# A change to a kernel

A Trainium2 kernel in Tile. Each change is traced through the code before it is run; then its result is given, and at the end why.

## The inputs

From the reference program:

~~~python
D_MODEL = 1024
BATCH = 1
SEQ = 512
DEPTH = 1
PLE_DIM = 256
EPS = 1e-6
GLA_HEADS = 4
GLA_DK = D_MODEL // 2 // GLA_HEADS
GLA_DV = D_MODEL // GLA_HEADS
GLA_RANK = 16
GLA_TAU = 16.0
GLA_CHUNK = 64
GLA_QK_W = GLA_HEADS * GLA_DK
GLA_V_W = GLA_HEADS * GLA_DV
ATT_GROUPS = ((128, 1), (512, 4), (2048, 16))
ATT_HEADS_PER_GROUP = 4
ATT_HEAD_DIM = 128
N_ATT_GROUPS = len(ATT_GROUPS)
N_ATT_HEADS = N_ATT_GROUPS * ATT_HEADS_PER_GROUP
ATT_W = ATT_HEADS_PER_GROUP * ATT_HEAD_DIM
ATT_BLOCK = 128
REL_BUCKETS = 32
REL_MAX_DIST = 2048
D_FF = 4 * D_MODEL
NEG_INF = -1e30
SPLIT_SIZES = (GLA_QK_W, GLA_QK_W, GLA_V_W, GLA_V_W, GLA_RANK,
               N_ATT_GROUPS * 3 * ATT_W, 2 * D_MODEL)
IN_COLS = sum(SPLIT_SIZES)
kernel_name = "hybrid_gla_dilated_attn_gated_block"
_drawn_inputs = setup_inputs
def setup_inputs(seed: int = 0) -> dict:
    key = jax.random.key(seed)
    ks = jax.random.split(key, 20)
    def nrm(k, shape, scale):
        return jax.random.normal(k, shape, jnp.float32) * scale
    return {
        "x": nrm(ks[0], (BATCH, SEQ, D_MODEL), 1.0),
        "p": nrm(ks[1], (DEPTH, BATCH, SEQ, PLE_DIM), 1.0),
        "ln1": 1.0 + nrm(ks[2], (DEPTH, D_MODEL), 0.02),
        "w_in": nrm(ks[3], (DEPTH, D_MODEL, IN_COLS), D_MODEL ** -0.5),
        "w_a2": nrm(ks[4], (DEPTH, GLA_RANK, GLA_QK_W), GLA_RANK ** -0.5),
        "b_a": nrm(ks[5], (DEPTH, GLA_QK_W), 0.1),
        "gla_gn": 1.0 + nrm(ks[6], (DEPTH, GLA_V_W), 0.02),
        "w_o_gla": nrm(ks[7], (DEPTH, GLA_V_W, D_MODEL), GLA_V_W ** -0.5),
        "w_o_attn": nrm(ks[8], (DEPTH, ATT_W, D_MODEL), ATT_W ** -0.5),
        "w_out": nrm(ks[9], (DEPTH, D_MODEL, D_MODEL), D_MODEL ** -0.5),
        "ln2": 1.0 + nrm(ks[10], (DEPTH, D_MODEL), 0.02),
        "w_mlp1": nrm(ks[11], (DEPTH, D_MODEL, D_FF), D_MODEL ** -0.5),
        "w_mlp2": nrm(ks[12], (DEPTH, D_FF, D_MODEL), D_FF ** -0.5),
        "ln3": 1.0 + nrm(ks[13], (DEPTH, D_MODEL), 0.02),
        "w_pp": nrm(ks[14], (DEPTH, PLE_DIM, D_MODEL), PLE_DIM ** -0.5),
        "w_pg": nrm(ks[15], (DEPTH, D_MODEL, D_MODEL), D_MODEL ** -0.5),
        "rel_bias": nrm(ks[16], (REL_BUCKETS, N_ATT_HEADS), 0.5),
        "ln_f": 1.0 + nrm(ks[17], (D_MODEL,), 0.02),
    }
def setup_inputs(seed=0):
    import zlib
    import numpy as np
    out = dict(_drawn_inputs(seed))
    spreads = {}
    factors = {'ln1': 4.029,
     'b_a': 3.896,
     'gla_gn': 8.0,
     'ln2': 12.282,
     'ln3': 200.0,
     'ln_f': 23.689,
     'rel_bias': 2.988,
     'p': 8.0,
     'w_pp': 8.0,
     'w_pg': 8.0}
    for name, (base, spread) in spreads.items():
        noise = np.random.default_rng([zlib.crc32(name.encode()), seed]).standard_normal(out[name].shape)
        drawn = base * np.exp(spread * noise) if base else spread * noise
        out[name] = __import__('jax').numpy.asarray(drawn.astype(out[name].dtype))
    for name, factor in factors.items():
        out[name] = (out[name] * factor).astype(out[name].dtype)
    return out
~~~

## The kernel

This version passes the check below. Parts that the changes do not touch are left out, as marked.

~~~python
import math
from contextlib import ExitStack
import numpy as np
import concourse.bass as bass
import concourse.tile as tile
from concourse import mybir
from concourse._compat import with_exitstack
F32 = mybir.dt.float32
F32R = mybir.dt.float32r
I32 = mybir.dt.int32
AF = mybir.ActivationFunctionType
OP = mybir.AluOpType
AX = mybir.AxisListType
PSUM = bass.MemoryType.PSUM
DRAM = bass.MemoryType.DRAM
P = 128
T = 512
D = 1024
KC = D // P
EPS = 1e-6
NEG = -1e30
HD_SCALE = 128 ** -0.5
NS = 3
# ... lines 24 to 30 stand in the diff
def weight_units():
    u = []
    def fm(name, src, col, n, row=0):
        for j in range(n):
            u.append((f"{name}.{j}", "fm", src, row, col + j * P))
    def tm(name, src, col):
        for i in range(4):
            u.append((f"{name}.{i}", "tm", src, i * 2 * P, col))
    fm("q0", "w_in", att_col(0, 0), 4)
    u = u[NS:]
# ... lines 41 to 61 stand in the diff
    for i in range(2):
        quad(f"ga{i}", "w_in", GATE + i * 512)
    fm("og", "w_o_gla", 0, 8)
    fm("wo", "w_out", 0, 8)
    for q in range(8):
        quad(f"m1q{q}", "w_mlp1", q * 512)
    for what, sub, c in MLP2:
        if what == "plain":
            for kk in range(4 * c, 4 * c + 4):
                u.append((f"m2s{sub}.{kk}", "tm", "w_mlp2", kk * 2 * P, sub * 512))
        else:
            quad(f"m2s{sub}c{c}", "w_mlp2", sub * 512, chunk=c)
    for j in range(2):
        u.append((f"pp{j}.0", "tm", "w_pp", 0, j * 512))
    for j in range(2):
        tm(f"pg{j}", "w_pg", j * 512)
    return u
UNITS = weight_units()
UNIT = {u[0]: i for i, u in enumerate(UNITS)}
STAGES = (("A11", "B11", "a"), ("S1", "T1", "c"), ("A22", "T4", "d"), ("S2", "T2", "a"), ("A12", "B21", "b"),
# ... lines 82 to 88 stand in the diff
        if kind not in QUADS:
# ... lines 90 to 104 stand in the diff
def block_kernel(ctx, tc, xT, ws, pT, wts, wha, wa2, vec, lnf, rel, onehot, ident_d, mask_d, out):
    nc = tc.nc
    V, S, TE, SY, GP = nc.vector, nc.scalar, nc.tensor, nc.sync, nc.gpsimd
    const = ctx.enter_context(tc.tile_pool(name="const", bufs=1))
    st = ctx.enter_context(tc.tile_pool(name="st", bufs=2))
    wst = ctx.enter_context(tc.tile_pool(name="wst", bufs=NRAW))
    wsp = ctx.enter_context(tc.tile_pool(name="wsp", bufs=1))
    ar = ctx.enter_context(tc.tile_pool(name="ar", bufs=NU))
    mm = ctx.enter_context(tc.tile_pool(name="mm", bufs=4, space=PSUM))
    sm = ctx.enter_context(tc.tile_pool(name="sm", bufs=4, space=PSUM))
    dr = ctx.enter_context(tc.tile_pool(name="dr", bufs=1, space=DRAM))
    ctx.enter_context(tc.manual_schedule())
    def u32(name="u"):
        return ar.tile([P, T], F32, tag="u", name=name)
    def u32r(name="ur"):
        return ar.tile([P, T], F32R, tag="u", name=name)
    def mmt():
        return mm.tile([P, T], F32, tag="mm", name="mmt")
    def smt():
        return sm.tile([P, T], F32, tag="sm", name="smt")
    side, later = [], []
    pace, since = [2048], [0]
    def step(columns=None):
        if later:
            later.pop(0)()
        since[0] += columns or pace[0]
        if side and since[0] >= pace[0]:
            since[0] = (since[0] - pace[0]) % pace[0]
            g = side.pop(0)
            if next(g, "end") != "end":
                side.insert(min(WAYS - 1, len(side)), g)
    def drain():
        while side or later:
            step()
    ready, raw = {}, {}
    done = [-4]
    def load(name):
        w = wst.tile([P, 1024], F32, tag="w", name="w")
        SY.dma_start(w, wts[UNIT[name]])
# ... lines 144 to 158 stand in the diff
            GP.dma_start(w, wts[UNIT[f"{q}.A21"]], accum_op=OP.add)
        elif what == "S4":
            w = raw[f"{q}.S4"] = raw[f"{q}.S2"]
            V.tensor_tensor(w, w, raw[f"{q}.A12"], op=OP.add)
    def split_weights(tag, i, bufs):
        t = wsp.tile([P, 1024 + PAD], F32R, tag=tag, name=tag, bufs=bufs)
        o = SHIFT if OPERANDS[i] not in UNIT or UNITS[UNIT[OPERANDS[i]]][1] in QUADS else 0
        return t[:, o:o + 1024]
    def fetch(upto):
        while done[0] < min(upto, len(OPERANDS) - 1):
            i = done[0] = done[0] + 1
            if i >= 0:
                w, hi = ready[OPERANDS[i]]
                lo = split_weights("lo", i, NW - 1)
                V.tensor_tensor(lo, w, hi.bitcast(F32), op=OP.subtract)
                ready[OPERANDS[i]] = (hi, lo)
            if 0 <= i + 1 < len(OPERANDS):
                w = raw[OPERANDS[i + 1]]
                hi = split_weights("hi", i + 1, NW)
                S.activation(hi, w, AF.Copy)
                ready[OPERANDS[i + 1]] = (w, hi)
            if 0 <= i + 2 < len(OPERANDS):
                sums(i + 2)
            if 0 <= i + 3 < len(OPERANDS):
                prepare(i + 3)
    def weight(name, ahead=NW - 3):
        fetch(OPERAND[name] + ahead)
        return ready[name]
    def run(mms, n=PIECE, shared=False):
# ... lines 188 to 194 stand in the diff
            res += [(ps, lh, rh, i == 0, False), (ps, lh, rl, False, False), (ps, ll, rh, False, i == n - 1)]
        return res
    def cols(t, c):
        return t[0][:, c], t[1][:, c]
    def fm(name, rhs, off=0, w=None, ps=None):
        w = w or weight(name)
        ps = ps or mmt()
        run(three(ps, [(cols(w, slice(off + i * P, off + (i + 1) * P)), rhs[i]) for i in range(len(rhs))]))
        return ps
    def tmaj(name, lhs, evac, cls=False, tts=range(4)):
        n = len(lhs) // 2
        for i in range(n):
            weight(f"{name}.{i}", 0)
        for tt in tts:
            tok = slice(tt, T, 4) if cls else slice(tt * P, (tt + 1) * P)
            ps = mmt()
            mms = three(ps, [(cols(lhs[k], tok), cols(ready[f"{name}.{k // 2}"], slice((k % 2) * 512, (k % 2 + 1) * 512)))
                             for k in range(len(lhs))])
            if tt < 3:
                run(mms)
            else:
                for i in range(n):
                    run(mms[6 * i:6 * i + 6])
                    fetch(OPERAND[f"{name}.{n - 1}"] + i + 1 + (NW - 2 - n if n < 4 else 0))
            evac(tt, ps)
    HT = T // 2
    def halves(t):
        return slice(t * HT, (t + 1) * HT)
    def strassen(name, xo, finish, tm=False, scale=1.0, extra=None, acc=None):
        bank, sums = {}, acc or {}
        def stage(op, xname, b):
            wh, wl = weight(f"{name}.{op}")
            fresh = b not in bank
            if fresh:
                bank[b] = mmt()
            mms = []
            for pr in range(4):
                xh, xl = xo(xname, pr)
                for n in range(2):
                    o = bank[b][:, halves(n)]
                    if tm:
                        c, r = slice(n * P, (n + 1) * P), slice(pr * 256, (pr + 1) * 256)
                        three = ((xh[:, c], wh[:, r]), (xl[:, c], wh[:, r]), (xh[:, c], wl[:, r]))
                    else:
                        c = slice((2 * pr + n) * P, (2 * pr + n + 1) * P)
                        three = ((wh[:, c], xh), (wh[:, c], xl), (wl[:, c], xh))
                    for i, (l, r) in enumerate(three):
                        mms.append((o, l, r, fresh and not mms, pr == 3 and i == 2))
            run(mms, shared=True)
        def begin(c, b):
            def go():
                if acc:
                    return add(c[0], sums[c], sums[c], bank[b])
                sums[c] = u32()
                S.activation(sums[c], bank[b], AF.Copy, scale=-scale if c[0] else scale)
            later.insert(0, go)
        def end(c, b):
            later.append(lambda: finish(*c, sums[c], bank[b]))
        for i, s in enumerate(STAGES):
            stage(*s)
            for c, b in BEGIN.get(i, ()):
                begin(c, b)
            for c, b in END.get(i, ()):
# ... lines 258 to 263 stand in the diff
        else:
            V.scalar_tensor_tensor(out=out, in0=ps, scalar=-scale if m else scale, in1=s, op0=OP.mult, op1=OP.add)
    def split_hi(x, col=None):
        hi = u32r()
        if col is None:
            S.activation(hi, x, AF.Copy)
        else:
            S.activation(hi, x, AF.Copy, scale=col)
        return hi
    def split_lo(x, hi, col=None):
        lo = u32r()
        if col is None:
            V.tensor_tensor(lo, x, hi.bitcast(F32), op=OP.subtract)
        else:
            V.scalar_tensor_tensor(out=lo, in0=x, scalar=col, in1=hi.bitcast(F32), op0=OP.mult, op1=OP.subtract)
        return hi, lo
    def split(x, col=None):
        return split_lo(x, split_hi(x, col), col)
    def split_later(x, res, j):
        def first():
            hi = split_hi(x)
            later.append(lambda: res.__setitem__(j, split_lo(x, hi)))
        later.append(first)
    def rsqrt(r, ms, n):
        v = st.tile([P, n], F32, tag=f"rv{n}", name="rv", bufs=4)
        V.tensor_scalar(v, ms, EPS, None, op0=OP.add)
        GP.tensor_tensor(r, v, mh[:, 0:n], op=OP.pow)
    def square(x):
        t = u32()
        S.activation(t, x, AF.Square, scale=1.0 / 32.0)
        return t
    def rms_tok(acc, squared=False):
        ps = smt()
# ... lines 297 to 299 left out
        if squared:
            V.tensor_scalar(r, ps[:, 0:4], EPS, None, op0=OP.add)
# ... lines 302 to 305 left out
    def rms_gen(acc, res, wait=0, gap=0, squared=False):
        for _ in range(wait):
            yield
        r = rms_tok(acc[0], squared)
        for _ in range(gap):
# ... lines 311 to 315 left out
        for _ in range(2 + gap):
# ... lines 317 to 347 left out
    for _ in range(NWARM):
# ... lines 349 to 355 left out
    for k in range(KC):
        x, ln = xr[k], wr[k][:, NS * P:NS * P + 1]
        hi, lo = u32r(), u32r()
        c = slice(0, NS * P)
        S.activation(hi[:, c], wr[k][:, c], AF.Copy)
        xh = split_hi(x, ln)
# ... lines 362 to 365 left out
        elif k > 1:
            V.tensor_tensor(acc, acc, sq, op=OP.add)
        sq = square(x)
        xh, xl = xsr[k]
        for i in range(NS):
            c = slice(i * P, (i + 1) * P)
            TE.matmul(q0ps[i], lhsT=hi[:, c], rhs=xh, start=k == 0, stop=False)
            TE.matmul(q0ps[i], lhsT=hi[:, c], rhs=xl, start=False, stop=False)
            TE.matmul(q0ps[i], lhsT=lo[:, c], rhs=xh, start=False, stop=k == KC - 1)
    V.tensor_tensor(acc, acc, sq, op=OP.add)
# ... lines 376 to 382 left out
    xn, xs, tx = [], [None] * KC, {}
    def renorm():
        for j in range(KC + 1):
# ... lines 386 to 390 left out
            if j:
                xs[j - 1] = split_lo(*xn[j - 1])
            yield
    def minus(o, a, b):
        V.scalar_tensor_tensor(out=o, in0=a, scalar=-1.0, in1=b, op0=OP.mult, op1=OP.subtract)
    def xsums():
        t1, t2, t3, t4 = ([u32(), u32()] for _ in range(4))
        def x(g, p, k, t):
            return xn[4 * g + 2 * p + k][0][:, halves(t)]
        def sums(f):
            for g in range(2):
                for p in range(2):
                    f(g, p, halves(p))
                yield
        def splits(name, ts):
            his = [split_hi(ts[0]), split_hi(ts[1])]
            yield
            for g in range(2):
                tx[name, g] = split_lo(ts[g], his[g])
            yield
        yield from sums(lambda g, p, o: V.tensor_tensor(t1[g][:, o], x(g, p, 0, 0), x(g, p, 0, 1), op=OP.subtract))
        yield from splits("T1", t1)
        yield from sums(lambda g, p, o: minus(t2[g][:, o], t1[g][:, o], x(g, p, 1, 1)))
        yield from sums(lambda g, p, o: minus(t4[g][:, o], t2[g][:, o], x(g, p, 1, 0)))
# ... lines 415 to 422 stand in the diff
    def setup():
        yield from rms_gen([acc], norm1)
        side.append(renorm())
        GP.dma_start(mask, mask_d)
        wa = u32()
        GP.dma_start(wa, wa2)
        ra = u32()
        V.memset(ra[0:33, 0:12], NEG)
        GP.dma_start(ra[0:32, 0:12], rel)
        ohs = []
        for o, w in ((0, W0), (W0, 2 * W12)):
            oh = u32()
            GP.dma_start(oh[0:33, 0:w], onehot[:, o:o + w])
            ohs.append(oh)
        yield
        pha = smt()
# ... lines 439 to 442 left out
        V.tensor_tensor(ha, pha, norm1[1], op=OP.mult)
# ... lines 444 to 447 left out
        V.scalar_tensor_tensor(out=wb, in0=wah.bitcast(F32), scalar=cv[:, C_LO + 1:C_LO + 2], in1=wa,
                               op0=OP.mult, op1=OP.add)
        zin.extend([wb, split(ha)])
        yield
        c_dram = dr.tile([4, WB], F32, name="c_dram")
        for g, (o, w) in enumerate(((0, W0), (W0, W12), (W0 + W12, W12))):
            pc = smt()
            oh = ohs[0] if g == 0 else ohs[1][:, (g - 1) * W12:g * W12]
            TE.matmul(pc[0:4, 0:w], lhsT=ra[0:33, 4 * g:4 * g + 4], rhs=oh[0:33, 0:w], start=True, stop=True)
            cs = u32()
            V.tensor_copy(cs[0:4, 0:w], pc[0:4, 0:w])
            GP.dma_start(c_dram[:, o:o + w], cs[0:4, 0:w])
            yield
        cb_dram = dr.tile([4, P, WB], F32, name="cb_dram")
        for h in range(4):
            GP.dma_start(cb_dram[h], c_dram[h:h + 1, :].to_broadcast([P, WB]))
        yield
        for h in range(4):
# ... lines 466 to 471 left out
            GP.dma_start(bt[:, 0:256], band(0, 256))
            for g in (0, 1):
                GP.dma_start(bt[:, 256 + g * P:256 + (g + 1) * P], band(W0 + g * W12, P))
# ... lines 475 to 479 left out
    def qk0_evac(ps, scale):
        o = u32()
        V.scalar_tensor_tensor(out=o, in0=ps, scalar=scale, in1=norm1[1], op0=OP.mult, op1=OP.mult)
        return o
    def qk_cls(name, scale):
        res = []
        for j in range(4):
            o, ps = u32(), fm(f"{name}.{j}", xs)
            S.activation(c3(o), cm(ps), AF.Copy, scale=scale)
            res.append(o)
        return res
    def heads(name, scale, cls=False):
        res = [u32() for _ in range(4)]
        def finish(m, t, s, ps):
            for n in range(2):
                o, a, b = res[2 * n + m], s[:, halves(n)], ps[:, halves(n)]
                if cls:
                    o, a, b = c3(o)[:, :, t * 64:(t + 1) * 64], cm(a), cm(b)
                else:
                    o = o[:, halves(t)]
# ... lines 500 to 528 stand in the diff
        q3 = prob.rearrange("p (a k) -> p a k", a=2)
        if n0:
            for a, s in ((0, n0), (1, 0)):
                V.tensor_tensor(q3[:, a, s:], p3[:, a, s:], bias[:, s:], op=OP.add)
                V.tensor_reduce(nm[:, col + a:col + a + 1], q3[:, a, s:], axis=AX.X, op=OP.max, negate=True)
        else:
            V.tensor_tensor(q3, p3, bias[:, None, :].to_broadcast([P, 2, 256]), op=OP.add)
            V.tensor_reduce(nm[:, col:col + 2], q3, axis=AX.X, op=OP.max, negate=True)
        def exps():
            for a, s in ((0, n0), (1, 0)):
                S.activation(q3[:, a, s:], q3[:, a, s:], AF.Exp, bias=nm[:, col + a:col + a + 1],
                             accum_out=sums[:, col + a:col + a + 1])
        later.append(exps)
# ... lines 542 to 545 left out
    def scores12():
        for h in range(4):
            pss = [smt() for _ in range(2)]
            for cp in range(2):
                for a in range(2):
                    c = slice((2 * cp + a) * P, (2 * cp + a + 1) * P)
                    o = pss[cp][:, a * 256:(a + 1) * 256]
                    TE.matmul(o[:, 0:P], lhsT=q1[h][:, c], rhs=k1[h][:, c], start=True, stop=True)
                    TE.matmul(o[:, P:256], lhsT=q2[h][:, c], rhs=k2[h][:, c], start=True, stop=True)
            for cp in range(2):
                yield
# ... lines 557 to 562 stand in the diff
            yield
        s_dram = dr.tile([8, T], F32, name="s_dram")
        GP.dma_start(s_dram.rearrange("r (m c) -> m r c", c=4), st12.rearrange("p s (h c) -> p (s h) c", c=4))
        s_row = u32()
        GP.dma_start(s_row[0:32, 0:P], s_dram.rearrange("r (b t) -> (r b) t", b=4))
        for _ in range(6):
            yield
        pst = smt()
# ... lines 571 to 573 left out
    def scores0():
        for h in range(4):
            pss = [smt() for _ in range(2)]
            for b in (1, 2, 3, 0):
                a, lo = b % 2, 0 if b else P
                TE.matmul(pss[b // 2][:, a * 256 + lo:a * 256 + 256], lhsT=q0[h][:, b * P:(b + 1) * P],
                          rhs=k0[h][:, (b - 1) * P + lo:(b + 1) * P], start=True, stop=True)
            for bp in range(2):
                yield
                pr = u32()
                softmax(pss[bp], P if bp == 0 else 0, bias0[h], st0[:, 0, :], st0[:, 1, :], h * 4 + bp * 2, pr)
                p0.append(pr)
    cn0 = const.tile([P, 16], F32, name="cn0")
    cc = const.tile([P, 4, 4], F32, name="cc")
    def weights():
# ... lines 589 to 592 left out
        V.tensor_tensor(e0, nmx, st0[:, 0, :], op=OP.subtract)
        V.tensor_tensor(e1, nmx, sn[:, 0, :], op=OP.subtract)
        S.activation(e0, e0, AF.Exp)
        S.activation(e1, e1, AF.Exp)
# ... lines 597 to 600 left out
        V.tensor_tensor(dn, dn, e2, op=OP.add)
        V.reciprocal(dn, dn)
        V.tensor_tensor(cn0, e0, dn, op=OP.mult)
        V.tensor_tensor(cn1, e1, dn, op=OP.mult)
        yield
        yield
        pct = smt()
# ... lines 608 to 611 left out
        k_dram = dr.tile([4, T], F32, name="k_dram")
        GP.dma_start(k_dram.rearrange("h (b t) -> (h b) t", b=4), ct[0:16, 0:P])
        GP.dma_start(cc, k_dram.rearrange("h (m c) -> m h c", c=4))
        for _ in range(4):
# ... lines 616 to 620 left out
    def pv(h):
# ... lines 622 to 654 left out
        S.activation(u0, pu, AF.Copy)
        pu = smt()
        for c in range(4):
            sb, a = sbs[2 + c // 2], c % 2
            o = pu[:, c * P:(c + 1) * P]
            TE.matmul(o, lhsT=v1[c][:, hs], rhs=sb[:, a * 256:a * 256 + P], start=True, stop=False)
            TE.matmul(o, lhsT=v2[c][:, hs], rhs=sb[:, a * 256 + P:a * 256 + 256], start=False, stop=True)
        yield
        V.tensor_tensor(cm(u0), c3(pu), cm(u0), op=OP.add)
        split_later(u0, oa, h)
    gb_ = []
    def decay():
        ts, las = [], []
        for h in range(4):
            pz = smt()
            c = slice(h * P, (h + 1) * P)
            for i, r in enumerate(zin[1]):
# ... lines 672 to 675 left out
            S.activation(t, pz, AF.Abs, bias=ba)
            V.tensor_scalar(la, pz, ba, 0.0, op0=OP.add, op1=OP.min)
# ... lines 678 to 680 left out
        for t in ts:
            S.activation(t, t, AF.Exp, scale=-1.0)
            yield
        for t in ts:
            S.activation(t, t, AF.Ln, bias=1.0)
            yield
        for t, la in zip(ts, las):
            V.tensor_tensor(la, la, t, op=OP.subtract)
            V.tensor_tensor_scan(t, rst, la, 0.0, op0=OP.mult, op1=OP.add)
            gb_.append(t)
            yield
    def v8(ap):
        return ap.rearrange("p (n c) -> p n c", c=64)
    og, ons_ = [None] * KC, [None] * 4
    def mm3(o, l, lc, r, start, stop):
        for i, (a, b) in enumerate(((0, 0), (0, 1), (1, 0))):
            TE.matmul(o, lhsT=l[a][:, lc], rhs=r[b], start=start and i == 0, stop=stop and i == 2)
    def gla(h):
        b, q, k = gb_[h], gq[h], gk[h]
        b8 = v8(b)
        e, ex, ea = u32(), u32(), u32()
        ex8, ea8 = v8(ex), v8(ea)
        S.activation(e, b, AF.Exp, scale=1.0 / 16.0)
        V.tensor_tensor(ex8[:, 0::2, :], b8[:, 0::2, 63:64].to_broadcast([P, 4, 64]), b8[:, 0::2, :],
                        op=OP.subtract)
        V.tensor_tensor(ea8[:, 1::2, :], b8[:, 1::2, 63:64].to_broadcast([P, 4, 64]), b8[:, 1::2, :],
                        op=OP.subtract)
        yield
# ... lines 709 to 711 left out
        V.tensor_tensor(q, q, e, op=OP.mult)
        for t8, n in ((ex8, 0), (ea8, 1)):
            S.activation(t8[:, n::2, :], t8[:, n::2, :], AF.Exp, scale=1.0 / 16.0)
            S.activation(t8[:, 1 - n::2, :], b8[:, 1 - n::2, :], AF.Exp, scale=-1.0 / 16.0)
# ... lines 716 to 719 left out
        V.tensor_tensor(kx, k, ex, op=OP.mult)
        V.tensor_tensor(k, k, ea, op=OP.mult)
        V.tensor_tensor(kp8[:, 0::2, :], v8(kx)[:, 0::2, :], dec[:, 1::2, None].to_broadcast([P, 4, 64]), op=OP.mult)
        V.tensor_copy(kp8[:, 1::2, :], v8(k)[:, 1::2, :])
        yield
        V.tensor_copy(qp8[:, 0::2, :], q8[:, 0::2, :])
        V.tensor_tensor(qp8[:, 1::2, :], q8[:, 1::2, :], dec[:, 0::2, None].to_broadcast([P, 4, 64]), op=OP.mult)
        V.tensor_tensor(dab, dec[:, 0::2], dec[:, 1::2], op=OP.mult)
# ... lines 728 to 734 stand in the diff
            TE.transpose(pk[:, p * P:(p + 1) * P], kp[:, p * P:(p + 1) * P], ident)
        yield
        kt = (u32r(), u32r())
        S.activation(kt[0][:, kc], pk[:, kc], AF.Copy)
        pa = smt()
        for p in range(4):
            TE.matmul(pa[:, p * P + 64:(p + 1) * P], lhsT=kx[:, p * P:(p + 1) * P],
# ... lines 742 to 747 left out
        V.tensor_tensor(kt[1][:, kc], pk[:, kc], kt[0][:, kc].bitcast(F32), op=OP.subtract)
        at3, pa3 = (t.rearrange("p (a b) -> p a b", a=4) for t in (at, pa))
        V.copy_predicated(at3[0:64, :, 0:64], mask[0:64, None, 0:64].to_broadcast([64, 4, 64]), pa3[0:64, :, 0:64])
        S.activation(at3[0:64, :, 64:P], pa3[0:64, :, 64:P], AF.Copy)
# ... lines 752 to 754 left out
        pu = smt()
        for p in range(2):
            mm3(pu[:, p * 256:(p + 1) * 256], kt, slice(p * P, (p + 1) * P), vh[p], True, True)
# ... lines 758 to 760 left out
        s = [None] + [u32() for _ in range(2)]
        s.append(s[1][:, 256:512])
        s[1], s[2] = s[1][:, 0:256], s[2][:, 0:256]
        ss = [None] + [u32r() for _ in range(3)]
        V.tensor_copy(s[1], pu[:, 0:256])
        V.scalar_tensor_tensor(out=s[2], in0=s[1], scalar=dab[:, 1:2], in1=pu[:, 256:512], op0=OP.mult, op1=OP.add)
        pu = smt()
        mm3(pu[:, 0:256], kt, slice(2 * P, 3 * P), vh[2], True, True)
        yield
        V.scalar_tensor_tensor(out=s[3], in0=s[2], scalar=dab[:, 2:3], in1=pu[:, 0:256], op0=OP.mult, op1=OP.add)
        for p in range(1, 4):
            S.activation(ss[p][:, 0:256], s[p], AF.Copy)
        yield
        for p in range(1, 4):
            V.tensor_tensor(ss[p][:, 256:512], s[p], ss[p][:, 0:256].bitcast(F32), op=OP.subtract)
        yield
        sq, r, on, po = [], [], [], []
# ... lines 778 to 781 left out
        def outs(half):
            po.append(smt())
            for a in range(2):
                p = 2 * half + a
                c = slice(p * P, (p + 1) * P)
                o = po[half][:, a * 256:(a + 1) * 256]
                mm3(o, atr, c, vh[p], True, p == 0)
                if p:
                    mm3(o, qps, c, (ss[p][:, 0:256], ss[p][:, 256:512]), False, True)
        def sums(half):
            for a in range(2):
                c = slice(a * 256, (a + 1) * 256)
                S.activation(on[half][:, c], po[half][:, c], AF.Square, scale=1.0 / 16.0,
                             accum_out=sq[half][:, a:a + 1])
        def scaled(half):
            for a in range(2):
                c = slice(a * 256, (a + 1) * 256)
                S.activation(on[half][:, c], po[half][:, c], AF.Copy, scale=r[half][:, a:a + 1])
        outs(0)
        yield
        sums(0)
# ... lines 803 to 805 left out
        sums(1)
# ... lines 807 to 812 left out
    def gla_out(h):
        for f in range(2):
            j = 2 * h + f
            pts = smt()
# ... lines 817 to 822 left out
    def gla_split():
        for j in range(KC):
            split_later(rg[j], og, j)
            yield
    side.append(setup())
    q0t = fm("q0.3", xsr, ps=smt())
    q0 = [qk0_evac(p, HD_SCALE) for p in q0ps + [q0t]]
    k0 = [qk0_evac(fm(f"k0.{j}", xsr), 1.0) for j in range(4)]
# ... lines 831 to 836 stand in the diff
    k2 = heads("k2", 1.0, True)
# ... lines 838 to 845 stand in the diff
    v0 = values("v0")
    drain()
# ... lines 848 to 854 stand in the diff
    y_dram = dr.tile([KC, P, T], F32, name="y_dram")
    for j in range(KC):
        y = u32()
        S.activation(y, fm(None, oa, (j % 2) * 512, weight(f"oa.{j // 2}")), AF.Copy)
        S.dma_start(y_dram[j], y)
    rg, tb, ga = [], [], []
    def gates(name, i, res, make):
        new = [u32() for _ in range(4)]
        res.extend(new)
        def finish(m, t, s, ps):
            add(m, s, s, ps)
            later.append(lambda: make([4 * i + 2 * n + m for n in range(2)], [new[2 * n + m][:, halves(t)] for n in range(2)], s, t))
        strassen(f"{name}{i}", xs_op, finish)
    def silu(js, outs, s, t):
        g = u32()
        S.activation(g, s, AF.Sigmoid)
        def mult():
            for n in range(2):
                V.tensor_tensor(outs[n], s[:, halves(n)], g[:, halves(n)], op=OP.mult)
        later.append(mult)
    def sigmoid(js, outs, s, t):
        for n in range(2):
            S.activation(outs[n], s[:, halves(n)], AF.Sigmoid)
    def flush():
        while later:
            later.pop(0)()
# ... lines 881 to 888 stand in the diff
    side.extend(gla_out(h) for h in range(2, 4))
    for i in range(2):
        gates("gb", i, tb, sigmoid)
    def merge(j):
        y = u32()
        GP.dma_start(y, y_dram[j])
# ... lines 895 to 897 left out
    flush()
    later.extend(merge(j) for j in range(KC))
    for i in range(2):
        gates("ga", i, ga, sigmoid)
        if i == 0:
            side.append(gla_split())
    drain()
    pace[0] = 2048
    mix = [None] * KC
    for j in range(KC):
        py = fm(f"og.{j}", og)
        V.tensor_tensor(ga[j], py, ga[j], op=OP.mult)
        V.tensor_tensor(tb[j], tb[j], ga[j], op=OP.add)
        if j < KC - 1:
            split_later(tb[j], mix, j)
        else:
            mix[j] = split(tb[j])
    drain()
    xx = []
    for j in range(KC):
        t = u32()
        GP.dma_start(t, xT[j * P:(j + 1) * P, :])
        xx.append(t)
    def normed(j, col, res, acc):
        x, c = xx[j], cv[:, col + j:col + j + 1]
        def first():
            hi, sq = split_hi(x, c), square(x)
            def second():
                res[j] = split_lo(x, hi, c)
                if j:
                    V.tensor_tensor(acc[0], acc[0], sq, op=OP.add)
                else:
                    acc.append(sq)
            later.append(second)
        later.append(first)
# ... lines 933 to 936 left out
    def x1_tile(j):
# ... lines 938 to 949 left out
        def left():
# ... lines 951 to 957 left out
        def sums():
            (_, b12), (b21, b22), t1 = blk[g]
            t2, t3, t4 = u32(), u32(), u32()
# ... lines 961 to 965 left out
        def splits(i):
            def go():
                if i < 4:
                    his.append(split_hi(srcs[i + 1]))
                xop[names[i], g] = split_lo(srcs[i], his[i])
            return go
        return [first] + {2: [left], 3: [sums] + [splits(i) for i in range(5)]}.get(j % 4, [])
    for j in range(KC):
        ps = fm(f"wo.{j}", mix)
        V.tensor_tensor(xx[j], xx[j], ps, op=OP.add)
# ... lines 976 to 980 left out
    def quad(q):
        def finish(m, t, s, ps):
            add(m, s, s, ps)
            def positive():
                V.tensor_scalar(s, s, 0.0, None, op0=OP.max)
            def act():
                if q // 2 in SEVEN:
                    S.activation(s, s, AF.Square)
                    hb[q, m, t] = s
                    return
                for n in range(2):
                    j = 4 * q + 2 * n + m
                    if hid[j] is None:
                        hid[j] = u32()
                    S.activation(hid[j][:, halves(t)], s[:, halves(n)], AF.Square)
            later.extend([positive, act])
        strassen(f"m1q{q}", x1_op, finish, extra=first_splits(0) if q == 7 else None)
# ... lines 998 to 1009 left out
    def hid_sums(c):
        def blocks(k, t):
            return [hb[2 * c + g, k, t] for g in range(2)]
        def sums(f, *args):
            res = [u32() for _ in range(2)]
# ... lines 1015 to 1019 left out
        def splits(name, ts):
            his = [split_hi(t) for t in ts]
            yield
            for g in range(2):
                hx[name, c, g] = split_lo(ts[g], his[g])
            yield
# ... lines 1026 to 1036 left out
        t3 = sums(less, b22, b12)
# ... lines 1038 to 1040 left out
    drain()
# ... lines 1042 to 1077 left out
    def m2_seven(sub, c, last):
        def finish(m, t, x, ps):
            add(m, x, x, ps)
            msum[sub][m, t] = x
        def xo(name, pr):
            return cols(hx[name, c, pr // 2], halves(pr % 2))
        strassen(f"m2s{sub}c{c}", xo, finish, extra=first_splits(0) if last else None,
                 acc=msum[sub])
    def m2_plain(sub, c, first, last):
        if first:
            pss[sub] = [mmt() if sub else smt() for _ in range(4)]
        for kk in range(4 * c, 4 * c + 4):
            wh, wl = weight(f"m2s{sub}.{kk}")
            mms = []
            for k in (2 * kk, 2 * kk + 1):
                xh, xl = hs.pop(k)
# ... lines 1094 to 1103 left out
    for i, (what, sub, c) in enumerate(MLP2):
# ... lines 1105 to 1130 left out
    drain()
# ... lines 1132 to 1179 left out
    def evac_pg0(tt, ps):
        if len(x2t) < 8:
            drain()
        gated_all(ps, tt, tt, tt)
        V.tensor_scalar(sp2[:, tt:tt + 1], ss2[:, tt:tt + 1], EPS, None, op0=OP.add)
        V.tensor_tensor(x2t[tt], x2t[tt], lnb[0], op=OP.mult)
# ... lines 1186 to 1189 left out
        S.activation(o, x2t[tt], AF.Copy, scale=fr[:, tt:tt + 1])
# ... lines 1191 to 1194 left out
        V.scalar_tensor_tensor(out=o[:, 0:n], in0=x2t[4 + tt][:, c], scalar=fr[:, tt:tt + 1], in1=lnb[1][:, c],
                               op0=OP.mult, op1=OP.mult)
        SY.dma_start(out[tt * P:(tt + 1) * P, 512 + c.start:512 + c.stop], o[:, 0:n])
    def evac_pg1(tt, ps):
        gated_all(ps, 4 + tt, tt, 4 + tt)
        scale_out(tt, 4 + tt)
        put(tt, slice(0, 512))
    tmaj("pg0", x2s, evac_pg0)
    tmaj("pg1", x2s, evac_pg1, tts=range(3))
    tok = slice(3 * P, 4 * P)
    parts, sgs = [slice(0, LAST), slice(LAST, 512)], []
    for c in parts:
        ps, n = mmt(), c.stop - c.start
        run(three(ps[:, 0:n], [(cols(x2s[k], tok), cols(ready[f"pg1.{k // 2}"], slice((k % 2) * 512 + c.start, (k % 2) * 512 + c.stop)))
# ... lines 1209 to 1212 left out
    squares(sgs[0], 7, parts[0], 8)
    gated(sgs[1], 7, parts[1])
    V.tensor_scalar(sp2[:, 3:4], ss2[:, 8:9], sp2[:, 3:4], None, op0=OP.add)
    squares(sgs[1], 7, parts[1], 9)
    scale_out(3, 9)
    put(3, slice(256, 512))
    put(3, slice(0, 256))
# ... lines 1220 to 1237 left out
def _layout(inputs):
    f = {k: np.asarray(v) for k, v in inputs.items()}
    src = {k: f[k][0] for k in ("w_in", "w_o_gla", "w_o_attn", "w_out", "w_mlp1", "w_mlp2", "w_pp", "w_pg")}
    wts = np.empty((len(UNITS), P, 1024), np.float32)
    for i, (_, kind, s, r, c) in enumerate(UNITS):
        w = src[s]
        if kind == "fm":
# ... lines 1245 to 1250 stand in the diff
            a = w[r // 2 * D:(r // 2 + 1) * D].reshape(4, 2, P, -1)[:, r % 2, :, c:c + 3 * P]
            a = np.stack([a[..., :P], a[..., 2 * P:]], axis=2).transpose(1, 0, 2, 3)
        else:
            a = w[:, c:c + 256].reshape(4, P, 2, P).transpose(1, 2, 0, 3)
        wts[i] = a.reshape(P, 1024)
    wha = np.zeros((P, KC, 32), np.float32)
    wha[:, :, :16] = src["w_in"][:, GHA:GHA + 16].reshape(KC, P, 16).transpose(1, 0, 2)
    wha[:, :, 16:] = wha[:, :, :16]
    wa2 = np.tile(f["w_a2"][0], (8, 1))
    vec = np.concatenate([v.reshape(-1, P).T for v in (f["ln2"][0], f["ln3"][0],
                                                       f["b_a"][0], f["gla_gn"][0], f["ln1"][0])]
                         + [np.tile(np.repeat(np.float32([[0, 1], [1, -1]]), 16, axis=0), (4, 1))], axis=1)
    c = att_col(0, 0)
    start = np.concatenate([src["w_in"][:, c:c + NS * P].reshape(KC, P, NS * P),
                            f["ln1"][0].reshape(KC, P, 1)], axis=2)
    return {
        "xT": np.ascontiguousarray(f["x"][0].T),
        "ws": np.ascontiguousarray(start),
        "pT": np.ascontiguousarray(f["p"][0, 0].T),
        "wts": wts,
# ... lines 1271 to 1273 left out
        "lnf": f["ln_f"].reshape(1, D),
# ... lines 1275 to 1279 left out
def kernel(**inputs):
    import concourse.bacc as _bacc
    from concourse.bass_utils import run_bass_kernel_spmd as _run
    nc = _bacc.Bacc("TRN2", target_bir_lowering=False, num_devices=1, dynamic_dma_scratch_size=8192)
    arrays, args = {}, []
    for name, a in _layout(inputs).items():
        arrays[f"in_{name}_dram"] = a
        args.append(nc.dram_tensor(f"in_{name}_dram", a.shape, mybir.dt.from_np(a.dtype), kind="ExternalInput").ap())
    args.append(nc.dram_tensor("out_0_dram", (T, D), F32, kind="ExternalOutput").ap())
# ... lines 1289 to 1292 left out
~~~

## The check

Each version is built for the chip and then run in the instruction-level simulator with its race detector on. The run must end, and the outputs must be finite and agree with the reference within bounds. A version can fail by a data race, a semaphore race, a deadlock, NaN or inf, wrong values, a read of memory that it has not written, or a refusal by the build. The simulator fills memory that was never written with NaN and refuses most reads of bytes that still belong to an earlier tile. Tile gives a tile its slot at its first write; tiles of one tag take their slots in the order in which the code first writes them, while other ready work may be reordered; a deadlock over slots is found when the kernel is built. The race detector takes semaphore waits and drains, with what follows from them, as order. Queue order serves between TensorE's matmuls and transposes, except in the row-tile case below; on another engine it does not order a compute instruction's write after an earlier compute instruction's read, whatever the distance. It also counts as data races, when nothing orders them, two engines on one PSUM bank and 32-partition quadrant, reads included; two matmuls from different row tiles of one tiling mode into one bank and quadrant; and two Pool instructions in which different Q7 cores both read or both write the same 16 partitions, the cores being counted from each operand's start partition. A wait on an engine's compute instruction covers its earlier compute instructions. Most reads of SBUF or PSUM bytes last written under another tensor's name are refused, padding included.

## Change 1, to the kernel above

~~~diff
--- before.py
+++ after.py
@@ -24,7 +24,7 @@
 GQ, GK, GV, GR, GHA, ATT, GATE = 0, 512, 1024, 2048, 3072, 3088, 7696
 def att_col(g, which):
     return ATT + (g * 3 + which) * 512
-QUADS = ("quad", "quadt")
+QUADS = ("quad", "quadt", "quadw")
 MLP2 = (("plain", 0, 0), ("seven", 0, 1), ("seven", 1, 1), ("plain", 0, 2), ("seven", 0, 3), ("seven", 1, 3),
         ("plain", 1, 0), ("plain", 1, 2))
 SEVEN = sorted({c for what, _, c in MLP2 if what == "seven"})
@@ -41,21 +41,23 @@
     def quad(name, src, col, kind="quad", chunk=0):
         for m, k in ((0, 0), (1, 0), (1, 1), (0, 1)):
             u.append((f"{name}.A{m + 1}{k + 1}", kind, src, 2 * chunk + k, col + m * (P if kind == "quad" else 256)))
+    def quadw(name, src, cs):
+        for m, k in ((0, 0), (1, 0), (1, 1), (0, 1)):
+            for i in range(2):
+                u.append((f"{name}.A{m + 1}{k + 1}.{i}", "quadw", src, 2 * i + k, cs[m]))
     fm("k0", "w_in", att_col(0, 1), 4)
     fm("q1", "w_in", att_col(1, 0), 4)
     quad("k1", "w_in", att_col(1, 1))
     quad("q2", "w_in", att_col(2, 0))
     quad("k2", "w_in", att_col(2, 1))
-    quad("v1", "w_in", att_col(1, 2), "quadt")
-    quad("v2", "w_in", att_col(2, 2), "quadt")
+    quadw("v12", "w_in", (att_col(1, 2), att_col(2, 2)))
     quad("v0", "w_in", att_col(0, 2), "quadt")
     quad("gq", "w_in", GQ)
     quad("gk", "w_in", GK)
-    quad("gv0", "w_in", GV, "quadt")
+    quadw("gv", "w_in", (GV, GV + 512))
     for j in range(4):
         u.append((f"oa.{j}", "half", "w_o_attn", 0, j * 2 * P))
     quad("r0", "w_in", GR)
-    quad("gv1", "w_in", GV + 512, "quadt")
     quad("r1", "w_in", GR + 512)
     for i in range(2):
         quad(f"gb{i}", "w_in", GATE + D + i * 512)
@@ -82,7 +84,10 @@
           ("S4", "B22", "c"), ("S3", "T3", "a"))
 BEGIN = {0: (((0, 0), "a"),), 1: (((1, 1), "c"),), 2: (((1, 0), "d"),), 3: (((0, 1), "a"),)}
 END = {4: (((0, 0), "b"),), 5: (((0, 1), "c"),), 6: (((1, 1), "a"), ((1, 0), "a"))}
-LEAD = 5
+WIDE = (("A11", "B11", "a"), ("S1", "T1", "c"), ("S2", "T2", "a"), ("A12", "B21", "b"), ("S3", "T3", "a"),
+        ("S4", "B22", "c"), ("A22", "T4", "a"))
+WBEGIN = {0: ((0, 0), "a"), 1: ((1, 1), "c"), 2: ((0, 1), "a")}
+WEND = {3: ((0, 0), "b"), 4: ((1, 1), "a"), 5: ((0, 1), "c"), 6: ((1, 0), "a")}
 def operand_order():
     names = []
     for name, kind, *_ in UNITS:
@@ -90,15 +95,30 @@
             names.append(name)
         elif name.endswith("A11"):
             names += [f"{name[:-3]}{a}" for a, _, _ in STAGES]
+        elif name.endswith("A11.0"):
+            names += [f"{name[:-5]}{a}.{i}" for a, _, _ in WIDE for i in range(2)]
     return names
 OPERANDS = operand_order()
 OPERAND = {n: i for i, n in enumerate(OPERANDS)}
-EARLY = {max(i - LEAD, 0): n[:-4] for n, i in OPERAND.items() if n.endswith(".A11")}
+EARLY = {}
+def early():
+    after_wide = False
+    for n, i in OPERAND.items():
+        q, _, what = n.partition(".")
+        if what == "S1":
+            EARLY.setdefault(max(i - (4 if after_wide else 7), 0), []).append((n, f"{q}.A21", f"{q}.A22"))
+            after_wide = False
+        elif what[:3] == "S1.":
+            EARLY.setdefault(i - 4, []).append((n, f"{q}.A21.{what[3:]}", f"{q}.A22.{what[3:]}"))
+            after_wide = True
+        elif what[:3] == "S3.":
+            EARLY.setdefault(i - 2, []).append((n, f"{q}.A11.{what[3:]}", f"{q}.A21.{what[3:]}"))
+early()
 C_LN2, C_LN3, C_BA, C_GN, C_LN1, C_LO, C_N = 0, 8, 16, 20, 28, 36, 38
 W0, W12 = 384, 256
-NU, NW, PIECE, WAYS = 71, 5, 8, 2
+NU, NW, PIECE, WAYS = 67, 5, 8, 2
 PAD, SHIFT = 128, 32
-NRAW = 6
+NRAW = 8
 LAST = 384
 NWARM = 8
 @with_exitstack
@@ -144,15 +164,18 @@
         return w
     def prepare(i):
         name = OPERANDS[i]
-        if i in EARLY:
-            q = EARLY[i]
-            w = raw[f"{q}.S1"] = load(f"{q}.A21")
-            GP.dma_start(w, wts[UNIT[f"{q}.A22"]], accum_op=OP.add)
+        for n, a, b in EARLY.get(i, ()):
+            w = raw[n] = load(a)
+            GP.dma_start(w, wts[UNIT[b]], accum_op=OP.add)
         if name in UNIT:
             raw[name] = load(name)
     def sums(i):
-        q, _, what = OPERANDS[i].rpartition(".")
-        if what == "S2":
+        q, _, what = OPERANDS[i].partition(".")
+        if what[:3] in ("S2.", "S4."):
+            a, b = ("S1", "A11") if what[1] == "2" else ("S2", "A12")
+            w = raw[OPERANDS[i]] = raw[f"{q}.{a}{what[2:]}"]
+            V.tensor_tensor(w, w, raw[f"{q}.{b}{what[2:]}"], op=OP.add)
+        elif what == "S2":
             w = raw[f"{q}.S2"] = raw[f"{q}.S1"]
             V.tensor_tensor(w, w, raw[f"{q}.A11"], op=OP.add)
             w = raw[f"{q}.S3"] = raw[f"{q}.A11"]
@@ -188,7 +211,7 @@
         for i in range(0, len(mms), n):
             for o, l, r, a, b in mms[i:i + n]:
                 TE.matmul(o, lhsT=l, rhs=r, start=a, stop=b, skip_group_check=shared)
-            step(PIECE * r.shape[-1])
+            step(n * r.shape[-1])
     def three(ps, pairs):
         res, n = [], len(pairs)
         for i, ((lh, ll), (rh, rl)) in enumerate(pairs):
@@ -258,6 +281,35 @@
                 end(c, b)
             if extra:
                 extra(i)
+    def wide(name, xo, finish):
+        bank, sums = {}, {}
+        def begin(m, t, n, b):
+            def go():
+                sums[m, t, n] = u32()
+                S.activation(sums[m, t, n], bank[b][n], AF.Copy, scale=-1.0 if m else 1.0)
+            return go
+        def end(m, t, n, b):
+            return lambda: finish(m, t, n, sums.get((m, t, n)), bank[b][n])
+        for i, (op, xname, b) in enumerate(WIDE):
+            fresh = b not in bank
+            if fresh:
+                bank[b] = [smt() if b == "b" else mmt() for _ in range(2)]
+            for pr in range(4):
+                wh, wl = weight(f"{name}.{op}.{pr // 2}")
+                xh, xl = xo(xname, pr)
+                r = slice((pr % 2) * 512, (pr % 2 + 1) * 512)
+                mms = []
+                for n in range(2):
+                    c = slice(n * P, (n + 1) * P)
+                    for k, (l, w) in enumerate(((xh, wh), (xl, wh), (xh, wl))):
+                        mms.append((bank[b][n], l[:, c], w[:, r], fresh and not pr and not k, pr == 3 and k == 2))
+                run(mms, 3, shared=True)
+            if i in WBEGIN:
+                (m, t), b = WBEGIN[i]
+                later[0:0] = [begin(m, t, n, b) for n in range(2)]
+            if i in WEND:
+                (m, t), b = WEND[i]
+                later.extend(end(m, t, n, b) for n in range(2))
     def add(m, out, s, ps, scale=1.0):
         if scale == 1.0:
             V.tensor_tensor(out, s, ps, op=OP.subtract if m else OP.add)
@@ -415,8 +467,21 @@
         yield from splits("T4", t4)
         yield from splits("T2", t2)
         yield from sums(lambda g, p, o: V.tensor_tensor(t3[g][:, o], x(g, p, 1, 1), x(g, p, 0, 1), op=OP.subtract))
-        yield from splits("T3", t3)
+        while not q1_done:
+            yield
+        for g in range(2):
+            for p in range(2):
+                S.activation(xs[4 * g + 2 * p][0][:, halves(1)], t3[g][:, halves(p)], AF.Copy)
+        yield
+        for g in range(2):
+            for p in range(2):
+                hi, lo = cols(xs[4 * g + 2 * p], halves(1))
+                V.tensor_tensor(lo, t3[g][:, halves(p)], hi.bitcast(F32), op=OP.subtract)
+        yield
+    q1_done = []
     def xs_op(name, pr):
+        if name == "T3":
+            return cols(xs[2 * pr], halves(1))
         if name in ("B11", "B21", "B22"):
             return cols(xs[2 * pr + int(name[1]) - 1], halves(int(name[2]) - 1))
         return cols(tx[name, pr // 2], halves(pr % 2))
@@ -500,29 +565,39 @@
                 add(m, o, a, b, scale)
         strassen(name, xs_op, finish, scale=scale)
         return res
-    def values(name, parts=False):
+    def values(name):
         res = {}
         def finish(m, t, s, ps):
             add(m, s, s, ps)
             res[m, t] = s
-            if parts:
-                split_later(s, res, (m, t))
         strassen(name, xs_op, finish, tm=True)
         return res
+    def whole(m, s, ps):
+        if s is None:
+            s = u32()
+            S.activation(s, ps, AF.Copy, scale=-1.0 if m else 1.0)
+        else:
+            add(m, s, s, ps)
+        return s
+    def values_parts(name):
+        res = {}
+        def finish(m, t, n, s, ps):
+            split_later(whole(m, s, ps), res, (m, 2 * t + n))
+        wide(name, xs_op, finish)
+        return res
     def values_cls(name):
-        v_dram = dr.tile([T, 512], F32, name="v_dram")
-        res, left = [], [4]
-        def finish(m, t, s, ps):
-            add(m, s, s, ps)
-            GP.dma_start(v_dram[t * HT:(t + 1) * HT, m * HT:(m + 1) * HT].rearrange("(n p) c -> p n c", n=2),
-                         s.rearrange("p (n c) -> p n c", n=2))
-            left[0] -= 1
-            if not left[0]:
+        v_dram = [dr.tile([T, 512], F32, name=f"v{m}_dram") for m in range(2)]
+        res, left = [[], []], [4, 4]
+        def finish(m, t, n, s, ps):
+            s, r = whole(m, s, ps), (2 * t + n) * P
+            GP.dma_start(v_dram[m][r:r + P, :], s)
+            left[m] -= 1
+            if not left[m]:
                 for c in range(4):
                     v = u32()
-                    GP.dma_start(v, v_dram.rearrange("(m c) f -> c m f", c=4)[c])
-                    res.append(v)
-        strassen(name, xs_op, finish, tm=True)
+                    GP.dma_start(v, v_dram[m].rearrange("(m c) f -> c m f", c=4)[c])
+                    res[m].append(v)
+        wide(name, xs_op, finish)
         return res
     def softmax(ps, n0, bias, nm, sums, col, prob):
         p3 = ps.rearrange("p (a k) -> p a k", a=2)
@@ -557,6 +632,7 @@
                 pr = u32()
                 softmax(pss[cp], 0, bias12[h], st12[:, 0, :], st12[:, 1, :], h * 4 + cp * 2, pr)
                 p12.append(pr)
+            yield
         done12 = []
         later.append(lambda: done12.append(1))
         while not done12:
@@ -728,7 +804,7 @@
         at = u32()
         GP.memset(at, 0.0)
         yield
-        vh = [cols(gv[h // 2][h % 2, p // 2], halves(p % 2)) for p in range(4)]
+        vh = [cols(gv[h // 2, p], halves(h % 2)) for p in range(4)]
         kc = slice(0, 3 * P)
         pk = smt()
         for p in range(3):
@@ -831,6 +907,7 @@
     drain()
     side.append(xsums())
     q1 = qk_cls("q1", HD_SCALE)
+    q1_done.append(True)
     side.append(scores0())
     k1 = heads("k1", 1.0, True)
     q2 = heads("q2", HD_SCALE, True)
@@ -838,8 +915,7 @@
     drain()
     side.append(scores12())
     pace[0] = 3072
-    v1 = values_cls("v1")
-    v2 = values_cls("v2")
+    v1, v2 = values_cls("v12")
     drain()
     pace[0] = 2048
     side.append(weights())
@@ -848,7 +924,7 @@
     side.extend([pv(0), pv(1), pv(2), decay(), pv(3)])
     gq = heads("gq", HD_SCALE)
     gk = heads("gk", 1.0)
-    gv = [values("gv0", True)]
+    gv = values_parts("gv")
     drain()
     pace[0] = 4096
     side.extend(gla(h) for h in range(2))
@@ -881,8 +957,6 @@
     gates("r", 0, rg, silu)
     flush()
     side.extend(gla_out(h) for h in range(2))
-    gv.append(values("gv1", True))
-    flush()
     side.extend(gla(h) for h in range(2, 4))
     gates("r", 1, rg, silu)
     flush()
@@ -1245,6 +1319,8 @@
             a = w[r:r + D, c:c + P].reshape(8, P, P).transpose(1, 0, 2)
         elif kind == "tm":
             a = w[r:r + 2 * P, c:c + 512].reshape(2, P, 512).transpose(1, 0, 2)
+        elif kind == "quadw":
+            a = w.reshape(4, 2, P, -1)[r // 2 * 2:r // 2 * 2 + 2, r % 2, :, c:c + 512].transpose(1, 0, 2)
         elif kind == "quadt":
             a = w.reshape(4, 2, P, -1)[:, r, :, c:c + 256].transpose(1, 0, 2)
         elif kind == "quad":
~~~

### Trace

1. The hunks in order:
 - `QUADS` gains "quadw".
 - `quadw` units replace v1/v2 by v12, and gv0/gv1 by gv.
 - `WIDE`, `WBEGIN` and `WEND` are new. `operand_order` and `EARLY` are rewritten.
 - `NU` goes 71 to 67 (tag "u"). `NRAW` goes 6 to 8 (tag "w").
 - `prepare` and `sums` know the `.0`/`.1` operands. `step(n * ...)` changes the pacing.
 - `wide` uses two mm banks each for a and c, and two sm banks for b.
 - `xsums` writes T3 into the `xs` tiles once `q1_done` holds. `xs_op` reads it there.
 - `values_parts` and `whole` are new, `values_cls` is rewritten. `scores12` gains a yield.
 - `vh` is indexed `gv[h // 2, p]`. The calls change, gv1 and its flush go, and `_layout` gains quadw.

2. Algebra of `WIDE`. Kernel signs are S1=A21+A22, S2=S1+A11, S3=A11+A21, S4=S2+A12, T1=B11-B12, T2=-T1-B22, T4=-T2-B21, T3=B22-B12. Bank a holds A11·B11, then +S2·T2, then +S3·T3, then +A22·T4. (0,0) takes a after stage 0 plus b. (0,1) takes a after stage 2 plus c after stage 5. (1,1) is -(S1·T1)-a after stage 4. (1,0) is -a after stage 6, through `whole` with s None and `scale=-1.0`. All four match the old `END` results.

3. Is bank a read in code order before it is rewritten? The begins go to the front of `later`, and each stage makes 4 pr × 2 pieces = 8 steps, so they run in the next stage. The ends of stage 4 must run within stage 5's 8 steps. In v12 little stands ahead. In gv, stage 3's two ends spawn 4 more callbacks, 6 in all, against stage 4's 8 pops; a few side callbacks leave only a small residue. This closes on `later.extend(end(m, t, n, b) for n in range(2))` with 8 pops following. Start flags: `fresh and not pr and not k` gives each n bank one clearing matmul, and the two n are separate banks, so no open group loses its bits.

4. Layout. For unit i, block k, r=2i+k: `[r // 2 * 2:r // 2 * 2 + 2, r % 2]` takes row groups a=2i,2i+1 of parity k. The kernel reads `.{pr // 2}` at `(pr % 2) * 512`, contraction tile 2pr+k, which agrees with `xs[2 * pr + k]`. Head h covers gv columns 256h: m=h//2, `halves(h % 2)`, token tile p=2t+n. This agrees.

5. Raw weights, with A11.0 of a wide product at index 0. Fetch step j does lo(j), hi(j+1), sums(j+2), prepare(j+3). S2.0 (index 4) is summed in place at j=2, after lo of S1.0 at j=2. S4.0 (index 10) is summed at j=8, after lo of S2.0 at j=4. Live at prepare 7 to 10: S1 ×2, A12 ×2, S3 ×2 = 6 of 8. At the join with k2 it is 5, and with v0 (early at 11) it is 5. Narrow to narrow peaks at 5. No slot cycle in tag "w". Space: +2×4096 for "w" and -4×2048 for "u" gives zero change.

6. T3 in place. The overwritten block is `xs[4g+2p]`, half 1, which is B12. The stages name B11, B21, B22 and the T's, never B12. The full-width reader `qk_cls("q1")` is finished before `q1_done.append(True)`. `xsums` has 14 yields before its wait. Twelve pass in q1's 12 steps, the rest within about 8 steps of k1, before stage 6 at step 18. The write precedes the read of T3.

7. sm banks: b0 and b1 are held over stage 3, and `scores12` holds one pair at a time, released by its additions, so 4 of 4. In gv, `pv` and `decay` may still run beside b; lines 622 to 654 are left out, so this sum cannot be formed.

8. mm banks: at the start of gv, gk's a and perhaps c are live while a0 and a1 are taken: at most 4. c0 and c1 come 8 steps later. This closes.

9. Tag "u" around the gla phase. `gv = values_parts("gv")` keeps 8 entries of (hi, lo), where the old code kept 4 entries until r0 was done. Tiles live when `drain()` after gv ends:
 - `xs`: 8 pairs = 16, read later by the gates.
 - `tx`: T1, T2, T4 for two g, as pairs = 12.
 - `gq` 4, `gk` 4, `gb_` 4 = 12.
 - `gv`: 16, since gla(2) and gla(3) read `gv[1, p]` later.
 - `oa`: 4 heads, as pairs = 8, read by all eight `fm(None, oa, ...)`.
 The sum is 64 of 67. In the old code it was 16+16+12+8+8 = 60 of 71, leaving 11.

10. What follows at once? `pace[0] = 4096`, `side.extend(gla(h) for h in range(2))`, then y0's `fm`: 12 matmuls as pieces of 8 and 4, each step counting 8 × 512 = 4096, so each step advances one generator. Step 1 runs gla(0) to its first yield: `e, ex, ea = u32(), u32(), u32()` are all written there, reaching 67. WAYS is 2, so step 2 runs gla(1), whose `S.activation(e, b, AF.Exp, scale=1.0 / 16.0)` needs a 68th slot, and its ex and ea need a 69th and 70th.

11. Does anything earlier in code order release a slot? gla(0)'s e is released by `V.tensor_tensor(q, q, e, op=OP.mult)`, after its first yield, hence after gla(1)'s first part. Its b is still read there by the exponentials. `oa` is released only by y7's matmuls, whose mm banks need the ScalarE copies of y0 to y3, queued behind gla(1)'s blocked `e`. VectorE stands at gla(1)'s ex, ahead of gla(0)'s product. Under `tc.manual_schedule()` with code order this is a cycle. Were ready work moved ahead, gla(0)'s e and b could be freed first, so the finding leans on that order.

12. Could the count be too high? The hi of `xs` is made in left-out lines 386 to 390. `split_lo` allocates each lo by `u32r()`, and the hi is read by every gate. Overshoot is 3, so three tiles outside the tag would be needed. Later pressure points the same way: in r0 the base is 56, against 52 before, with four slots fewer, two gla bodies holding states and splits, and r0's `new` and sums tiles. The margin there is worse by 8 than in the version that passed.

13. Weighing. Algebra, layout, raw slots, mm banks and the T3 overwrite hold. The fault that stands is tag "u": 70 tiles are wanted of 67 in the first two steps of the `oa` products, and the release lies behind the blocked instructions. The forecast is a deadlock over slots found when the kernel is built. The remaining doubt is the left-out lines and any freedom of reordering.

Verdict before the run: it deadlocks (chance of passing: 30 in 100).

### Result

The version deadlocked.

~~~text
DeadlockException: Deadlock detected!
Tile u_3324 (needed by I-3327, InstActivation from kernel.py::779) is waiting for a slot of tag 'u' (without tag= or offset=, a tile's tag is its name) of pool 'ar' (bufs=67); all of that tag's slots are held by u_2241, u_2242, u_2243, u_2244, u_2587, u_2610, u_2611, u_2612, u_2613, u_2660, u_2736, u_2797, u_3314, u_3315, u_3316, ur_2523, ur_2548, ur_2569, ur_2599, ur_2795, ur_2809, ur_3006, ur_3011, ur_3160, ur_3165, ur_3176, ur_3181, ur_3209, ur_3214, ur_3225, ur_3230, ur_3255, ur_3260, ur_3271, ur_3276, ur_3288, ur_3290, ur_3292, ur_3294, ur_423, ur_454, ur_456, ur_494, ur_496, ur_531, ur_5 [cut]
Tile w_3743 (needed by I-3744, InstDMACopy from kernel.py::163) is waiting for a slot of tag 'w' (without tag= or offset=, a tile's tag is its name) of pool 'wst' (bufs=8); all of that tag's slots are held by w_3193, w_3242, w_3266, w_3302, w_3369, w_3505, w_3667, w_3707.
Tile mmt_3431 (needed by I-3432, InstMatmult from kernel.py::213) is waiting for a slot of tag 'mm' of pool 'mm' (bufs=4); all of that tag's slots are held by mmt_3305, mmt_3333, mmt_3371, mmt_3401.
If the tiles on a line above must be live at the same time, raise bufs= for their tag or give some of them another tag.
  line 1365, in kernel: with tile.TileContext(nc) as tc:
~~~

## Trying a fix

Steps 9 to 11 found it: u_3314 to u_3316 are likely gla(0)'s three, u_3324 gla(1)'s first; 64 + 3 fills bufs=67. The w and mm lines follow. The u list is cut. Parking gv's m=1 tiles in DRAM restores the former margin, 11.

~~~diff
--- before.py
+++ after.py
@@ -581,9 +581,13 @@
         return s
     def values_parts(name):
-        res = {}
+        res, rest = {}, dr.tile([4, P, T], F32, name="gv_dram")
         def finish(m, t, n, s, ps):
-            split_later(whole(m, s, ps), res, (m, 2 * t + n))
+            s = whole(m, s, ps)
+            if m:
+                GP.dma_start(rest[2 * t + n], s)
+            else:
+                split_later(s, res, (m, 2 * t + n))
         wide(name, xs_op, finish)
-        return res
+        return res, rest
     def values_cls(name):
         v_dram = [dr.tile([T, 512], F32, name=f"v{m}_dram") for m in range(2)]
@@ -925,5 +929,5 @@
     gq = heads("gq", HD_SCALE)
     gk = heads("gk", 1.0)
-    gv = values_parts("gv")
+    gv, gv_dram = values_parts("gv")
     drain()
     pace[0] = 4096
@@ -958,4 +962,10 @@
     flush()
     side.extend(gla_out(h) for h in range(2))
+    drain()
+    for p in range(4):
+        v = u32()
+        GP.dma_start(v, gv_dram[p])
+        split_later(v, gv, (1, p))
+    flush()
     side.extend(gla(h) for h in range(2, 4))
     gates("r", 1, rg, silu)
~~~

The base becomes 56 of 67, the 11 spare slots of the passing kernel, through the oa products and r0. The drain finishes the first two heads before four tiles return and are split, standing in for gv1's steps. Remaining risks are the MLP phases, where 67 slots replace 71 without the T3 saving, and the raw-weight ring, whose later order the first fault hid. These leave the outcome open. Chance of passing: 60 in 100.

The patched version passed the check.

The pass confirms that parking half of `gv` ends the stall; it was not run on a chip. The patch cures the fault. The base of 56 holds only through the `oa` products: in r0 the eight `oa` tiles are released, so the base there is 48 of 67, with 19 spare as in the passing kernel's 52 of 71. It gives up keeping the m=1 tiles in SBUF, and the added `drain()` gives up an overlap between the first heads and r1. No run tested that `drain()` alone, nor shows that it is needed. The `NU` and `NRAW` line is another place to mend. That `u_3314` to `u_3316` are `gla(0)`'s tiles rests on code order.

## Why change 1 failed

The rule, from the message and the code: a tile's first write that finds all slots of its tag held waits until one is released, and here, under `tc.manual_schedule()`, the release came from instructions queued behind that wait. Before the change only half of the value products was split by this point, with 71 slots, so two heads could write their first three tiles each: 66 in all.

On a chip. The build stops while the instructions are being ordered, so no program exists and nothing reaches a chip.

The trace in hindsight. Steps 9 to 11 decided it and hold. The result settles the doubt in steps 11 to 13: ready work was not moved ahead to free the slots, and the left-out lines hid no smaller count.

Step 7 left the "sm" sum open because of the left-out `pv` lines; no "sm" line appears in the message, and the patched version passes with those banks unchanged. Step 12's r0 base of 56 was not reached in the failing version, and the patched version holds eight fewer there, so neither run tests it. That the phases after r0 fit in 67 slots is shown by the pass.

To carry over. When a change lowers a tag's `bufs` or keeps more of its tiles live at once, add up the live tiles at each point where new ones are first written, counting every interleaved generator that starts before the first one releases anything. Where the sum exceeds `bufs`, see whether the release of a slot is queued behind the write that waits for it.
